# A change to a kernel

A Trainium2 kernel in raw Bass. Each change is traced through the code before it is run; then its result is given, and at the end why.

## The inputs

From the reference program:

~~~python
D_MODEL = 1024
BATCH = 1
SEQ = 512
DEPTH = 2
CHUNK = 64
N_MIXERS = 2
GLA_HEADS = 4
GLA_DK = D_MODEL // 2
GLA_DV = D_MODEL
GLA_DK_HEAD = GLA_DK // GLA_HEADS
GLA_DV_HEAD = GLA_DV // GLA_HEADS
GLA_GATE_RANK = 16
GLA_GATE_TAU = 16.0
GLA_IN_WIDTH = 2 * GLA_DK + 2 * GLA_DV + GLA_GATE_RANK
ATT_HEADS = 16
ATT_HEAD_DIM = D_MODEL // ATT_HEADS
LEFT_CHUNKS = 8
BAND = (LEFT_CHUNKS + 1) * CHUNK
MAX_REL = 128
N_REL = 2 * MAX_REL + 1
D_FF = 4 * D_MODEL
DEEPNORM_ALPHA = (2.0 * DEPTH) ** 0.25
DEEPNORM_BETA = (8.0 * DEPTH) ** -0.25
LN_EPS = 1e-5
RMS_EPS = 1e-6
NEG_INF = -1e30
N_GLA_LAYERS = (DEPTH + 1) // 2
N_ATT_LAYERS = DEPTH // 2
HGRN_HEADS = 4
HGRN_KEY = 128
HGRN_VAL = 128
HGRN_KW = HGRN_HEADS * HGRN_KEY
HGRN_VW = HGRN_HEADS * HGRN_VAL
HGRN_CHUNK = 64
POOL_WINDOWS = (2, 4, 8, 16)
POOL_GROUP = 128
POOL_WIDTH = POOL_GROUP * len(POOL_WINDOWS)
FOX_HEADS = 16
FOX_HEAD_DIM = 64
FOX_WIDTH = FOX_HEADS * FOX_HEAD_DIM
FOX_BLOCK = 128
N_ODD = DEPTH // 2
def setup_inputs(seed=0):
    out = dict(first_inputs(seed))
    for name, value in second_inputs(seed + 1).items():
        if name != "x":
            out[name + "_2"] = value
    return out
def setup_inputs(seed=0):
    import zlib
    import numpy as np
    out = dict(_drawn_inputs(seed))
    spreads = {}
    factors = {'gla_b_gk': 6.422,
     'gla_g_norm': 8.0,
     'att_b_in': 7.44,
     'att_rel_bias': 7.17,
     'norm_g_2': 2.943,
     'ada_b_2': 2.992,
     'hgrn_lb_2': 7.488,
     'hgrn_onorm_g_2': 7.82,
     'pool_scale_2': 8.0,
     'fox_qnorm_g_2': 8.0,
     'fox_knorm_g_2': 8.0}
    for name, (base, spread) in spreads.items():
        noise = np.random.default_rng([zlib.crc32(name.encode()), seed]).standard_normal(out[name].shape)
        drawn = base * np.exp(spread * noise) if base else spread * noise
        out[name] = __import__('jax').numpy.asarray(drawn.astype(out[name].dtype))
    for name, factor in factors.items():
        out[name] = (out[name] * factor).astype(out[name].dtype)
    return out
~~~

## The kernel

This version passes the check below. Parts that the changes do not touch are left out, as marked.

~~~python
from contextlib import ExitStack
import concourse.bass as bass
from concourse import mybir
F32 = mybir.dt.float32
F32R = mybir.dt.float32r
U32 = mybir.dt.uint32
ALU = mybir.AluOpType
ACT = mybir.ActivationFunctionType
AX = mybir.AxisListType.X
P = 128
SEQ = 512
D = 1024
ST = SEQ // P
KT = D // P
COLS = 512
HK = 4
FF = 4 * D
FB = FF // COLS
CH = 64
NC = SEQ // CH
DEPTH = 2
# ... lines 22 to 31 left out
RING = 4
# ... lines 33 to 40 left out
def build(nc, T, out):
    ctx = ExitStack()
    def sb(name, shape, dt=F32, where=None):
        return (where or ctx).enter_context(nc.sbuf_tensor(name, shape, dt))
    def sem(name):
        return ctx.enter_context(nc.semaphore(name))
    with ctx:
        banks = ctx.enter_context(nc.psum_tensor("bank", [P, 8, COLS], F32))
        bank = [banks[:, i, :] for i in range(8)]
# ... lines 50 to 52 left out
        xT = sb("xT", [P, 2, KT, SEQ], F32R, where=x_ctx)
# ... lines 54 to 57 left out
        u32 = sb("u32", [P, 2, SEQ])
        vrow = u32[:, :, :].rearrange("p a b -> p (a b)")[:, 0:NV * P].rearrange("p (t n) -> p t n", n=P)
        cols = sb("cols", [P, NV * P])
        ident = sb("ident", [P, P])
        ones = sb("ones", [P, P])
# ... lines 63 to 67 left out
        csil = sb("csil", [P, 16])
        ctmp = sb("ctmp", [P, 16])
        modcol = sb("modcol", [P, 48])
        scol = sb("scol", [P, KT])
        bcol = sb("bcol", [P, KT])
# ... lines 73 to 87 left out
        def col(name, k=0, n=1):
            return cols[:, ROWS[name] + k:ROWS[name] + k + n]
        base, J = {}, 0
# ... lines 91 to 103 left out
        ADA = [kview(T["w_ada"][l]) for l in range(DEPTH)]
        raw_ld = [sem("raw_ld0"), sem("raw_ld1")]
        hi_made = sem("hi_made")
        lo_made = sem("lo_made")
        lo_part = sem("lo_part")
        w_used = sem("w_used")
        dve_step = sem("dve_step")
        act_step = sem("act_step")
        const_made = sem("const_made")
        def sems(stage, *names):
            return [sem(f"{n}_{stage}") for n in names]
        shared = {n: sem(n) for n in ("tr_done", "u_made", "xT_ready")}
        TS = {}
        for n, _ in PANELS:
# ... lines 118 to 120 left out
            TS[s] = {"k0": KT * len(TS), "tok_ready": sem("tok_ready_" + s), "bank_free": sem("bank_free_" + s), **shared}
        tile_done, tile0, var_made, sd_made = sem("tile_done"), {}, sem("var_made"), sem("sd_made")
# ... lines 123 to 130 left out
        ff_ada_ld, res_done = sems("ff", *[f"ada_ld{i}" for i in range(RING)]), sem("res_done")
# ... lines 132 to 135 left out
        def sp_half(sp, j, slot, src, peel=False):
            if not peel:
                sp.wait_ge(lo_made, j - 1)
            sp.dma_start(raw[:, slot], src).then_inc(raw_ld[slot], 16)
# ... lines 140 to 145 left out
        def sp_panels(sp, name, n, extra=None):
# ... lines 147 to 155 left out
        def act_high(act, q, slot, peel=False):
            act.wait_ge(raw_ld[slot], 16 * q + 16)
            if not peel:
                act.wait_ge(w_used, 2 * q + slot - 1)
# ... lines 160 to 166 left out
        def low_ready(pe, j, k):
            if k < HK - 1:
                pe.wait_ge(lo_part, (HK - 1) * j + k + 1)
            else:
                pe.wait_ge(lo_made, j + 1)
        def first_half(pe, j, kind, free, free_at, ts, before={}):
            for k, t in WAVE:
                if (k, t) in before:
                    before[k, t]()
                if t == 0:
                    low_ready(pe, j, k)
                    pe.wait_ge(ts["bank_free"], k + 1)
                if k == 0:
                    pe.wait_ge(free, free_at + t + 1)
                mm = pe_tile(pe, bank[t][:, :], 0, k, k, t, kind, k == 0, False,
                             (ts["xT_ready"], ts["k0"] + k + 1) if t == 0 else None)
            mm.then_inc(w_used, 1)
        def pe_tile(pe, out_ap, slot, k, kk, t, kind, start, stop, low_x=None):
            for n, (a, b) in enumerate([(0, 0), (0, 1), (1, 0)]):
                if a and low_x:
                    pe.wait_ge(*low_x)
                w = wsp[:, slot, b, k, :]
                if kind == "T":
                    l, r = wsp[:, slot, b, k, t * P:t * P + P], xT[:, a, kk, :]
                else:
                    l, r = xT[:, a, kk, t * P:t * P + P], w
                mm = pe.matmul(out_ap, l, r, start=(start and n == 0), stop=(stop and n == 2))
            return mm
        def pe_panel(pe, j, bk, kind, free, free_at, ts, first, last, between=None):
            if first:
                first_half(pe, j, kind, free, free_at, ts, {(3, 2): between} if between else {})
            for t, h in LAST_FIRST if last else [(t, h) for h in range(1 if first else 0, 2) for t in range(ST)]:
                if h == 0:
                    pe.wait_ge(free, free_at + t + 1)
                for k in range(HK):
                    if t == 0:
                        low_ready(pe, j + h, k)
                        if first:
                            pe.wait_ge(ts["xT_ready"], ts["k0"] + HK + k + 1)
                    mm = pe_tile(pe, bank[bk + t][:, :], h, k, HK * h + k, t, kind, h == 0 and k == 0, h == 1 and k == HK - 1)
                if t == 3:
                    mm.then_inc(w_used, 1)
                elif h == 1:
                    mm.then_inc(tile_done, 1)
        def pe_panels(pe, name, ts, runs, between=None):
            s = TS[ts]
            i0 = 0
            for kind, pairs in runs:
                def pair(i):
                    for b in range(2):
                        pe_panel(pe, base[name] + 4 * i + 2 * b, 4 * b, kind[b], s["bank_free"], 8 * i + 4 * b, s,
                                 b == 0 and isinstance(i, int), b == 1 and kind == "NN", between)
                if pairs > 1:
                    with pe.Fori(i0, i0 + pairs) as i:
# ... lines 221 to 223 left out
                i0 += pairs
        def wait_tile(eng, name, panel, t):
            if t < 3:
                eng.wait_ge(tile_done, tile0[name] + 3 * panel + t + 1)
            else:
                eng.wait_ge(w_used, base[name] + 2 * panel + 2)
        def act_evac(act, name, ts, i, fn):
            for b in range(2):
                act_ahead(act, name, 2 * i + b, 0)
                for t in range(4):
                    if t == 3 and b == 0:
                        act_ahead(act, name, 2 * i, 1)
# ... lines 236 to 249 stand in the diff
                pe.wait_ge(s["tok_ready"], 1 + k // HK)
                if k == 0:
                    pe.wait_ge(mod_made, 4)
                elif k in (2, 3):
                    pe.wait_ge(g_sem["g"], ST + k + 1)
                for t in range(ST):
                    mm = pe.transpose(bank[k][:, t * P:t * P + P], gg[:, t, k * P:k * P + P], ident[:, :])
                mm.then_inc(s["tr_done"], 1)
        def pe_transposes_hgrn(pe, ks):
            s = TS["mid_even_out"]
            for k in ks:
                if k in (0, 3, KT - 1):
                    pe.wait_ge(s["tok_ready"], {0: 1, 3: 2, KT - 1: 3}[k])
                elif k == 2:
                    pe.wait_ge(h_sem["pc"], 4)
                at = k * P - 3 * P if 3 <= k < KT - 1 else COLS + min(k, 3) * P
                for t in range(ST):
                    mm = pe.transpose(bank[k][:, t * P:t * P + P], tok[:, t, at:at + P], ident[:, :])
                mm.then_inc(s["tr_done"], 1)
        def pe_transposes_by_tile(pe, ts, need, ahead, between=None):
# ... lines 270 to 279 left out
            for k in range(KT):
# ... lines 281 to 286 left out
                turn(k, ST - 1).then_inc(s["tr_done"], 1)
        def act_transposed(act, ts, scale, bias, at_half=None):
            s = TS[ts]
            for k in range(KT):
# ... lines 291 to 300 stand in the diff
                    act.wait_ge(s["xT_ready"], s["k0"] + k - 1)
                kw = {}
                if scale is not None:
# ... lines 304 to 311 stand in the diff
            dve.wait_ge(s["bank_free"], k + 1)
            dve.tensor_tensor(xT[:, 1, k], u32[:, k % 2], xT[:, 0, k].bitcast(F32), ALU.subtract)\
               .then_inc(s["xT_ready"], 1)
        def dve_transposed(dve, ts, at_half=None):
            for k in range(KT):
                if k == HK and at_half:
                    at_half()
                dve_split_x(dve, ts, k)
        dcount, acount = [0], [0]
        def dchain(dve, ins):
            ins.then_inc(dve_step, 1)
            dcount[0] += 1
            dve.wait_ge(dve_step, dcount[0])
        def achain(act, ins):
            ins.then_inc(act_step, 1)
            acount[0] += 1
            act.wait_ge(act_step, acount[0])
        def sp_ff(sp, l, ada, rows):
# ... lines 330 to 332 left out
            def ada_tiles(m, ks, peel=False):
                for k in ks:
                    if not (peel and k < RING):
                        sp.wait_ge(s["ada_used"], KT * m + k - RING + 1)
                    if peel and k == RING - 1:
                        sp.wait_ge(hid["xT_ready"], hid["k0"] + KT)
                    sp.dma_start(ada_slot(l, k % RING).rearrange("p (l n) -> p l n", n=w), ada[:, k, :, bass.ds(m * w, w)])\
                      .then_inc(s["ada_ld"][k % RING], 16)
# ... lines 341 to 372 left out
        def pe_ff(pe, l):
            s = FS[f"ff{l}"]
            b = base[f"ff{l}"]
            ts = TS[f"hid_ff{l}"]
            def up(m, peel=False):
# ... lines 378 to 380 left out
                for h in range(1 if peel else 0, 2):
                    for t in range(4):
                        if h == 0:
                            pe.wait_ge(s["sq_done"], 4 * m - 4 + t + 1)
                        for k in range(HK):
                            if t == 0:
                                low_ready(pe, j + h, k)
                            if peel and t == 0:
                                pe.wait_ge(ts["xT_ready"], ts["k0"] + HK * h + k + 1)
                            mm = pe_tile(pe, bank[t][:, :], h, k, HK * h + k, t, "T", h == 0 and k == 0,
                                         h == 1 and k == HK - 1)
                        if h == 1 and t < 3:
                            mm.then_inc(s["ff1_tile"], 1)
                    mm.then_inc(w_used, 1)
# ... lines 395 to 405 left out
            def down(i, peel=False):
                j = b + 4 * i + 4
                pe.wait_ge(s["hT_ready"], 4 * i + 4)
                for n in range(2):
                    for t in range(ST):
# ... lines 411 to 413 left out
                        mm.then_inc(s["ff2_tile"] if t < 3 else w_used, 1)
            def down_pair():
                i, j = FB - 2, b + 4 * FB - 4
                for q, h in enumerate((hT[l], xT)):
                    pe.wait_ge(s["hT_ready"], 4 * (i + q) + 4)
                    for t in range(ST):
# ... lines 420 to 422 left out
                        if t == ST - 1:
                            mm.then_inc(w_used, 1)
                        elif q == 1:
                            mm.then_inc(s["ff2_tile"], 1)
                pe.wait_ge(s["sq_done"], 4 * FB)
                for t in range(ST):
                    for q, h in enumerate((hT[l], xT)):
                        columns = ()
                        if t == 0:
                            if q == 0:
                                pe.wait_ge(s["ada_used"], KT * FB)
# ... lines 434 to 436 left out
                        if t == ST - 1:
                            mm.then_inc(w_used, 1)
# ... lines 439 to 448 left out
            pe.wait_ge(mod_made, (5, 8)[l])
            for r, off in enumerate(mod_rows[l]):
                pe.wait_ge(s["acc_done"], 8 * (FB - 2) + 2 * r + 2)
                pe_modrow(pe, modacc[l], off, ST + 2 * r, mod_done)
            pe.wait_ge(s["acc_done"], 8 * (FB - 2) + 2 * ST)
            if l:
                pe_modcols(pe, modacc[l], range(24, 40), HK - 1, mod_done, at=SEQ - P)
        def act_ff(act, l):
            s = FS[f"ff{l}"]
            b = base[f"ff{l}"]
            def relu(m, t, peel=False):
                if t < 3:
                    act.wait_ge(s["ff1_tile"], 3 * m + t + 1)
                else:
                    act.wait_ge(w_used, b + (2 if peel else 4 * m))
# ... lines 464 to 494 left out
        def dve_ff(dve, l, cb, layers, gate, ln_at, before_pair, affine):
# ... lines 496 to 502 left out
            def residual(t, done):
                dve.tensor_tensor(tok[:, t], tok[:, t], lnrow[l][:, 0:1], ALU.mult).then_inc(res_done, 1)
                dve.wait_ge(res_done, 2 * ST * l + done + 1)
                dve.tensor_tensor(tok[:, t], tok[:, t], lnrow[l][:, 1:2], ALU.add).then_inc(res_done, 1)
# ... lines 507 to 511 left out
            def add(i, n, peel=False):
                c = slice(n * COLS, n * COLS + COLS)
                for t in range(ST):
# ... lines 515 to 517 left out
                    else:
                        dve.wait_ge(w_used, b + 4 * i + 4 + n + 1)
                    if peel:
                        ins = dve.tensor_copy(y, bank[4 + t][:, :])
                    else:
                        dve.wait_ge(s["acc_done"], 8 * i - 8 + 4 * n + t + 1)
                        ins = dve.tensor_tensor(y, bank[4 + t][:, :], y, ALU.add)
                    ins.then_inc(s["acc_done"], 1)
# ... lines 526 to 529 left out
            def add_pair(n, t, settled=False):
                c, m = slice(n * COLS, n * COLS + COLS), ST * n + t
                z = htmp[l][:, t % 2]
                if t < 3:
                    dve.wait_ge(s["ff2_tile"], 6 * (FB - 2) + 3 * n + t + 1)
                else:
                    dve.wait_ge(w_used, b + 4 * FB - 2 + 2 * n)
                y = bank[ST - ST * n + t][:, :]
                if settled:
                    dve.tensor_tensor(z, y, gate[:, c], ALU.mult).then_inc(s["acc_done"], 1)
                    dve.wait_ge(s["acc_done"], 8 * (FB - 2) + m + 1)
                    dchain(dve, dve.tensor_tensor(tok[:, t, c], tok[:, t, c], z, ALU.add))
                else:
                    dve.tensor_tensor(z, y, x[:, t, c], ALU.add).then_inc(s["acc_done"], 1)
                    dve.wait_ge(s["acc_done"], 8 * (FB - 2) + m + 1)
                    dchain(dve, dve.tensor_tensor(z, z, gate[:, c], ALU.mult))
                    dchain(dve, dve.scalar_tensor_tensor(tok[:, t, c], tok[:, t, c], ALPHA, z, ALU.mult, ALU.add))
                dve_statistics(dve, t, n)
            def ada(m, ks):
                acc = modacc[l][:, :].rearrange("p (l n) -> p l n", l=layers)[:, :, bass.ds(m * w, w)]
# ... lines 550 to 556 stand in the diff
                ada(i + 1, range(4, 6))
                add(i, 0, peel)
                ada(i + 1, range(6, 8))
                add(i, 1, peel)
# ... lines 561 to 572 left out
            dve.sem_inc(x_new, 1)
            for i in range(ST + 1, FB - 2):
# ... lines 575 to 587 left out
        def dve_mod_tile(dve, acc, w, k, c, ld, ld_at, used, done):
            dve.wait_ge(ld, ld_at)
            if k == 0:
                ins = dve.tensor_scalar(acc, w, c, None, ALU.mult)
            else:
                dve.wait_ge(used, done)
                ins = dve.scalar_tensor_tensor(acc, w, c, acc, ALU.mult, ALU.add)
            ins.then_inc(used, 1)
        def pe_modcols(pe, acc, blocks, bk, done, wrap=6 * KT, at=0):
            for b in blocks:
                a = b % wrap * P
                mm = pe.matmul(bank[bk][:, at + b:at + b + 1], acc[:, a:a + P], ones[:, 0:1], start=True, stop=True)
            if done:
                mm.then_inc(done, 1)
# ... lines 602 to 615 left out
        def act_normalised(act, name, t, ready):
# ... lines 617 to 619 left out
            for c in halves_of_last(t):
                act.activation(tok[:, t, c], tok[:, t, c], ACT.Identity, scale=rstd[:, t:t + 1], bias=shift[:, t:t + 1]).then_inc(ready, 1)
# ... lines 622 to 655 left out
        def dve_w16_split(dve, pad, done):
            dchain(dve, dve.memset(pad[:, :, :, :].bitcast(F32), 0.0))
            dchain(dve, dve.tensor_copy(pad[:, 0, :, 0:GLA_R], w16[:, :, :]))
            dve.sem_inc(done, 1)
            dve.tensor_tensor(pad[:, 1, :, 0:GLA_R], w16[:, :, :], pad[:, 0, :, 0:GLA_R].bitcast(F32), ALU.subtract)\
               .then_inc(done, 1)
        def dve_residual(dve, l, tiles):
            for t in tiles:
                dchain(dve, dve.tensor_tensor(x[:, t], tok[:, t], lnrow[l][:, 0], ALU.mult))
                ins = dve.tensor_tensor(x[:, t], x[:, t], lnrow[l][:, 1], ALU.add)
                dchain(dve, ins)
            if t == ST - 1:
                dve.sem_inc(x_new, 1)
# ... lines 669 to 677 stand in the diff
        gk = sb("gk", [P, GLA_H, SEQ], where=g_ctx)
        gv = sb("gv", [P, ST, D], where=g_ctx)
        gg = sb("gg", [P, ST, D], where=g_ctx)
        wgk2 = sb("wgk2", [2 * GLA_R, GLA_H * GLA_DK], where=g_ctx)
        ring0 = sb("ring0", [P, RING, COLS], where=g_ctx)
        acc0 = tok[:, :, :].rearrange("p s d -> p (s d)")
# ... lines 684 to 783 left out
        cumd = nc.dram_tensor("cumd", (HEADS, SEQ), F32, kind="Internal").ap()
        x_ld, w16_ld, gk2_ld, gate_ld, ln_ld = (sem(n) for n in ("x_ld", "w16_ld", "gk2_ld", "gate_ld", "ln_ld"))
        vtr_done, cols_made, esil_done = (sem(n) for n in ("vtr_done", "cols_made", "esil_done"))
        ada0_ld = [sem(f"ada0_ld{i}") for i in range(RING)]
        ada0_used = sem("ada0_used")
        mod_done, mod_made, lohi_made, gkT_done = sem("mod_done"), sem("mod_made"), sem("lohi_made"), sem("gkT_done")
        x_new = sem("x_new")
        brow_ld = sem("brow_ld")
        normed = sem("normed")
        out_ready = sem("out_ready")
        RS = {n: {"x": sem(f"x_made_{n}")} for n in ("even_in", "odd_in")}
# ... lines 795 to 803 stand in the diff
        GLA_S, GLA_D, GLA_O, GLA_KV = 0, 2, 4, 6
        GLA_PANEL = (0, 1, 2, 4, 3, 5)
        def gla_kv(n):
# ... lines 807 to 813 left out
        def gla_pe(pe):
            s = g_sem
            free = TS["in_gla_in"]["bank_free"]
            def piece(i):
                seq, (t, h) = 2 + i // 8, PIECE[i % 8]
                if h == 0:
# ... lines 820 to 822 left out
                    elif before // 4 % 2 == 0:
# ... lines 824 to 826 left out
                for k in range(HK):
                    if t == 0:
                        low_ready(pe, base["gla_in"] + 2 * seq + h, k)
                    mm = pe_tile(pe, bank[GLA_D + t % 2][:, :], h, k, HK * h + k, t, "N", h == 0 and k == 0, h == 1 and k == HK - 1)
                if t == 3:
                    mm.then_inc(w_used, 1)
# ... lines 833 to 839 stand in the diff
                        mm = pe.matmul(bank[GLA_S][0:2 * GLA_R, :], lohi[:, k].rearrange("p b r -> p (b r)"), xT[:, a, k, :],
                                       start=(k == 0 and a == 0), stop=(k == KT - 1 and a == 1))
                mm.then_inc(gkT_done, 1)
            def gate_logits(h):
# ... lines 844 to 848 left out
            def turned(h):
# ... lines 850 to 852 left out
                for c in range(ST):
                    mm = pe.transpose(bank[GLA_S][:, c * P:c * P + P], gke[:, h % 2, c * P:c * P + P], ident[:, :])
# ... lines 855 to 863 left out
            def chunk_states(h, part):
# ... lines 865 to 872 left out
                for n in range(4 * part, min(4 * part + 4, NC - 1)):
                    pp = slice((n % 2) * CH, (n % 2) * CH + CH)
# ... lines 875 to 877 left out
            def output(h):
# ... lines 879 to 882 left out
                for c in range(ST):
                    mm = pe.matmul(gla_o(h, c), gAT[:, h % 2, c, :], gv[:, c, h * GLA_DV:h * GLA_DV + GLA_DV], start=True, stop=False,
                                   skip_group_check=True)
                    for n in (2 * c, 2 * c + 1):
                        if n == 0:
                            continue
                        r = slice((n % 2) * CH, (n % 2) * CH + CH)
# ... lines 890 to 911 stand in the diff
                    pe_piece(pe, "gla_in", "in_gla_in", 1, 4, "T", h, t, free, ST)
                if h == 0:
                    gate_logits(0)
                    gate_logits(1)
            for i in range(4 * 8):
# ... lines 917 to 920 left out
                for h, at in enumerate((2, 4, 13, 17)):
                    if i == at:
                        turned(h)
                for h, at in enumerate((3, 5, 15, 20)):
                    if i == at:
                        scores(h)
                for h, at in enumerate((8, 12, 24, 28)):
                    if i in (at, at + 1):
                        chunk_states(h, i - at)
                for h, at in enumerate((11, 18, 27, 30)):
# ... lines 931 to 941 stand in the diff
                    if b == 39:
                        mm.then_inc(mod_done, 1)
                if i == 30:
                    pe.wait_ge(ada0_used, N0)
                    pe.wait_ge(mod_made, 3)
                    pe_modrow(pe, acc0, D, GLA_S, mod_done)
        def gla_act(act):
            s = g_sem
            free = TS["in_gla_in"]["bank_free"]
            def query_key(seq, t):
                if seq == 0 and t == 3:
                    act_ahead(act, "gla_in", seq, 1)
                wait_tile(act, "gla_in", seq, t)
                act.activation((gq, gk)[seq][:, t], bank[4 * seq + t][:, :], ACT.Copy).then_inc(free, 1)
            def evac(i):
# ... lines 957 to 959 left out
                wait_tile(act, "gla_in", seq, t)
# ... lines 961 to 1021 left out
        def gla_dve(dve, modulation):
# ... lines 1023 to 1027 left out
            def gates(h):
# ... lines 1029 to 1035 left out
                dve.tensor_tensor_scan(c, greset, c, 0.0, ALU.mult, ALU.add).then_inc(s["cum"], 1)
# ... lines 1037 to 1057 left out
            def taken(h):
# ... lines 1059 to 1070 left out
                dve.sem_inc(s["at"], 1)
            def states(h, part):
                dve.wait_ge(s["kv"], 2 * h + part + 1)
# ... lines 1074 to 1107 left out
                    dve.tensor_tensor(modcol[:, 24:40], bank[GLA_S][:, 24:40], col("b_ada", 24, 16), ALU.add).then_inc(mod_made, 1)
# ... lines 1109 to 1186 left out
        def pe_slot_piece(pe, name, ts, piece, first_free):
            half, i, number, kind, _, k0, k1, last, _ = piece
# ... lines 1189 to 1202 left out
        V_BANK = (2, 3, 0, 1)
        def pe_piece(pe, name, ts, seq, bk, kind, h, t, free, free_at, order=range(ST)):
# ... lines 1205 to 1247 left out
        def pe_pairs(pe, s, name, out_name, ts, work, qr, kr, v, pr, pt, mask, o_read, columns={}):
# ... lines 1249 to 1467 left out
        def fox_act(act):
            s = f_sem
            free = TS["in_odd_in"]["bank_free"]
            def copied(seq, t):
                wait_tile(act, "odd_in", seq, t)
                src = bank[seq % 2 * 4 + t][:, :]
                dst = tok[:, t, 0:COLS] if seq == 4 else fox_tile(ST * seq + t)
                if seq == 4:
                    src = bank[V_BANK[t]][:, :]
# ... lines 1477 to 1597 left out
        def fox_bias_load(eng, p):
            src = bass.AP(cumd.tensor, 2 * p * SEQ, [[0, P], [SEQ, 2], [1, SEQ]])
# ... lines 1600 to 1792 left out
        def hgrn_dve_bounds(dve):
# ... lines 1794 to 1799 left out
            dve.sem_inc(s["lb"], 1)
# ... lines 1801 to 1806 left out
        def hgrn_dve(dve):
# ... lines 1808 to 1813 left out
            for h in range(4):
                dve.wait_ge(TS["in_even_in"]["bank_free"], KT + ST + h + 1)
                dchain(dve, dve.tensor_scalar(hf[:, h], hf[:, h], omlb[:, h:h + 1], lb[:, h:h + 1], ALU.mult, ALU.add))
                dve.tensor_scalar(hk[:, h], hf[:, h], -1.0, 1.0, ALU.mult, ALU.add).then_inc(s["f"], 1)
            for h in range(4):
                dve.wait_ge(s["logf"], h + 1)
                dve.tensor_tensor_scan(hf[:, h], hreset, hf[:, h], 0.0, ALU.mult, ALU.add).then_inc(s["cum"], 1)
# ... lines 1821 to 1859 left out
            def states(h):
# ... lines 1861 to 1868 left out
                dve.sem_inc(s["state"], 1)
# ... lines 1870 to 1882 left out
            def pool(g):
                u, w, o = hu[:, g], POOLS[g], pools[:, g % 2]
                dve.wait_ge(TS["in_even_in"]["bank_free"], KT + 3 * ST + g + 1)
# ... lines 1886 to 1921 left out
            dve.sem_inc(ready, 1)
# ... lines 1923 to 1929 left out
            dve.sem_inc(ready, 1)
            def last_head():
                written(3)
                dve.wait_ge(s["out"], 16)
                dve.sem_inc(ready, 1)
            dve_transposed(dve, "mid_even_out", last_head)
        def by_two(a):
            return a.rearrange("p (two n) -> p two n", two=2)
        block = ctx.enter_context(nc.Block())
# ... lines 1939 to 1961 stand in the diff
            for r, (gate, piece) in enumerate([(gate1, 2), (gate2, 5)]):
# ... lines 1963 to 1969 stand in the diff
                ada0_tile(g)
            g = 2
            for j in range(2, 12):
# ... lines 1973 to 1979 left out
            sp.wait_ge(TS["mid_gla_out"]["xT_ready"], TS["mid_gla_out"]["k0"] + KT)
            sp_lnrow(sp, 0, 0)
            sp_ff(sp, 0, ADA[1].unsqueeze(2), [T["b_ada"][1, i * D:i * D + D] for i in (2, 5)])
# ... lines 1983 to 1996 left out
            sp.dma_start(pw[:, :, :], T["pool_w_2"][0].rearrange("g c d -> c g d")).then_inc(h_sem["pw"], 16)
            sp_panels(sp, "even_out", 2)
            sp.wait_ge(TS["mid_even_out"]["xT_ready"], TS["mid_even_out"]["k0"] + KT)
            sp.dma_start(fbf[:, :], T["fox_b_f_2"][0].unsqueeze(1)).then_inc(f_sem["bf"], 16)
            sp.dma_start(w16[:, :, :], W["odd_in"][:, :, 4 * D:4 * D + HEADS]).then_inc(w16_ld, 16)
# ... lines 2002 to 2016 left out
        def _(pool):
            def made(ins):
                ins.then_inc(const_made, 1)
# ... lines 2020 to 2050 left out
            def low(i, slot):
                pool.wait_ge(hi_made, 2 * i + slot + 1)
                for k in range(HK):
                    ins = pool.tensor_tensor(wsp[:, slot, 1, k], raw[:, slot, k], wsp[:, slot, 0, k].bitcast(F32), ALU.subtract)
                    ins.then_inc(lo_part if k < HK - 1 else lo_made, 1)
# ... lines 2056 to 2059 left out
        scale_at = lambda k: scol[:, k:k + 1]
        bias_at = lambda k: bcol[:, k:k + 1]
        @block.scalar
        def _(act):
            act.preload_act_table_set(LN_EXP)
            act.wait_ge(vtr_done, 1)
            act.activation(cols[:, :], bank[0][:, 0:NV * P], ACT.Copy).then_inc(cols_made, 1)
            act.wait_ge(cols_made, 1)
# ... lines 2068 to 2074 stand in the diff
            act_transposed(act, "mid_gla_out", lambda k: col("gla_g_norm", k), None)
            act_out(act, "gla_out")
            act_normalised_tiles(act, "gla_out", TS["hid_ff0"]["tok_ready"], base["gla_out"] // 2 + 2)
            act_transposed(act, "hid_ff0", scale_at, bias_at, lambda: act_high(act, base["ff0"] // 2, 1))
# ... lines 2079 to 2109 left out
        @block.tensor
        def _(pe):
            pe.wait_ge(vec_ld, 16)
            pe.wait_ge(const_made, 3)
# ... lines 2114 to 2126 stand in the diff
            pe_transposes_by_tile(pe, "hid_ff0", 2, KT - 1)
            pe_ff(pe, 0)
            pe.wait_ge(const_made, NCONST)
            pe_transposes_by_tile(pe, "in_att_in", 1, HK, lambda: pe.wait_ge(mod_made, 6))
# ... lines 2131 to 2134 left out
            pe_transposes_by_tile(pe, "in_even_in", 1, HK - 1, lambda: pe.wait_ge(mod_made, 9))
# ... lines 2136 to 2141 left out
            pe_out(pe, f_sem, "odd_out")
        @block.vector
        def _(dve):
            dve.wait_ge(esil_done, 1)
# ... lines 2146 to 2173 stand in the diff
            dve.sem_inc(lohi_made, 1)
            dve.tensor_tensor(lohi[:, :, 1, :], w16[:, :, :], lohi[:, :, 0, :].bitcast(F32), ALU.subtract).then_inc(lohi_made, 1)
            def modulation(tiles):
# ... lines 2177 to 2183 stand in the diff
                for n in range(2):
                    for t in range(ST):
                        wait_tile(dve, name, n, t)
                        dve_mix(dve, t, n, bank[4 * n + t][:, :], gate)
            def next_columns(at, bk, bias, done, off=0):
                c = slice(at, at + 16)
                dve.wait_ge(mod_done, done)
                dchain(dve, dve.tensor_tensor(modcol[:, c], bank[bk][:, off + at:off + at + 16], bias, ALU.add))
            def next_rows(l, one, done):
                dve.wait_ge(brow_ld, 32 * l + 32)
                for r, gate in enumerate((gate1, gate2)):
                    dve.wait_ge(mod_done, done + r)
                    for n in range(2):
                        c = slice(n * COLS, n * COLS + COLS)
                        dchain(dve, dve.scalar_tensor_tensor(gate[:, c], bank[4 + 2 * r + n][:, :], one, brow[l][:, r, c], ALU.add, ALU.add))
                dve.sem_inc(mod_made, 1)
            def rms_fold(l):
                dchain(dve, dve.tensor_scalar(ctmp[:, 0:8], modcol[:, 24 * l + 8:24 * l + 16], 1.0, None, ALU.add))
# ... lines 2202 to 2205 left out
            dve.sem_inc(ready, 1)
# ... lines 2207 to 2211 left out
            def before_pair0():
                next_columns(0, ST, col("b_ada", 48, 16), 5)
                dve_fold(dve, 0, 1, 0, 8)
                dve.sem_inc(mod_made, 1)
# ... lines 2216 to 2224 left out
            dve.sem_inc(mod_made, 1)
# ... lines 2226 to 2228 left out
            def before_pair1():
                next_columns(0, ST, col("ada_b_2", 0, 16), 9)
                rms_fold(0)
                dve.sem_inc(mod_made, 1)
# ... lines 2233 to 2241 left out
            dve.sem_inc(x_new, 1)
# ... lines 2243 to 2245 left out
            def gated(name, gate, new, halves):
                for n in range(2):
                    for t in range(ST):
# ... lines 2249 to 2251 left out
                        ins = dve.tensor_tensor(x[:, t, c], x[:, t, c], tok[:, t, c], ALU.add)
                        if n == 1 or halves:
                            ins.then_inc(new, 1)
            gated("even_out", gate1, RS["odd_in"]["x"], False)
            dve.sem_inc(x_new, 1)
# ... lines 2257 to 2295 left out
~~~

## The check

Each version is built for the chip and then run in the instruction-level simulator with its race detector on. The run must end, and the outputs must be finite and agree with the reference within bounds. A version can fail by a data race, a semaphore race, a deadlock, NaN or inf, wrong values, a read of memory that it has not written, or a refusal by the build. The simulator fills memory that was never written with NaN and refuses most reads of bytes that still belong to an earlier tile.

## Change 1, to the kernel above

~~~diff
--- before.py
+++ after.py
@@ -236,14 +236,17 @@
                     wait_tile(act, name, 2 * i + b, t)
                     fn(b, t, bank[4 * b + t]).then_inc(TS[ts]["bank_free"], 1)
             act_ahead(act, name, 2 * i + 1, 1)
-        def pe_turn_x(pe, k):
-            for t in range(ST):
-                mm = pe.transpose(bank[k][:, t * P:t * P + P], x[:, t, k * P:k * P + P], ident[:, :])
-            mm.then_inc(TS["in_gla_in"]["tr_done"], 1)
-        def pe_second_columns(pe):
-            pe.wait_ge(ada0_used, 2 * KT)
-            pe.wait_ge(lohi_made, 1)
-            pe_modcols(pe, acc0, [b + HK for b in FIRST_COLS], KT - 1, mod_done)
+        def pe_first_x(pe, g):
+            pe.wait_ge(x_ld, 16 * g + 16)
+            for k in (2 * g, 2 * g + 1):
+                if k >= 2:
+                    pe.wait_ge(TS["in_gla_in"]["bank_free"], k - 1)
+                for t in range(ST):
+                    mm = pe.transpose(bank[X_BANK + k % 2][:, t * P:t * P + P], x[:, t, k * P:k * P + P], ident[:, :])
+                mm.then_inc(TS["in_gla_in"]["tr_done"], 1)
+        def pe_first_columns(pe, g):
+            pe.wait_ge(ada0_used, KT * (g + 1))
+            pe_modcols(pe, acc0, [2 * g, 2 * g + 1, KT + 2 * g, KT + 2 * g + 1], KT - 1, vtr_done if g < HK - 1 else mod_done)
         def pe_transposes_gla(pe):
             s = TS["mid_gla_out"]
             for k in range(KT):
@@ -291,10 +294,10 @@
                 if k == HK and at_half:
                     at_half()
                 act.wait_ge(s["tr_done"], s["k0"] + k + 1)
-                if ts == "in_gla_in" and k == 0:
-                    act.wait_ge(lohi_made, 1)
-                elif ts == "in_gla_in" and k == HK:
-                    act.wait_ge(mod_made, 1)
+                src = bank[k]
+                if ts == "in_gla_in":
+                    src = bank[X_BANK + k % 2]
+                    act.wait_ge(lohi_made, k // 2 + 1)
                 elif ts == "hid_ff1" and k == 0:
                     act.wait_ge(mod_made, 7)
                 if k >= 2:
@@ -304,8 +307,8 @@
                     kw["scale"] = scale(k)
                 if bias is not None:
                     kw["bias"] = bias(k)
-                act.activation(u32[:, k % 2], bank[k][:, :], ACT.Identity, **kw).then_inc(s["u_made"], 1)
-                act.activation(xT[:, 0, k], bank[k][:, :], ACT.Identity, **kw).then_inc(s["bank_free"], 1)
+                act.activation(u32[:, k % 2], src[:, :], ACT.Identity, **kw).then_inc(s["u_made"], 1)
+                act.activation(xT[:, 0, k], src[:, :], ACT.Identity, **kw).then_inc(s["bank_free"], 1)
         def dve_split_x(dve, ts, k):
             s = TS[ts]
             dve.wait_ge(s["u_made"], s["k0"] + k + 1)
@@ -550,7 +553,7 @@
                 for k in ks:
                     t = ada_slot(l, k % RING).rearrange("p (l n) -> p l n", n=w)
                     dve_mod_tile(dve, acc, t, k, csil[:, cb + k:cb + k + 1], s["ada_ld"][k % RING],
-                                 16 * (KT // RING * (FB * l + m) + k // RING + 1), s["ada_used"], KT * m + k)
+                                 16 * (4 + KT // RING * (FB * l + m) + k // RING + 1), s["ada_used"], KT * m + k)
             def step(i, peel=False):
                 ada(i + 1, range(0, 4))
                 square(i + 1)
@@ -669,9 +672,11 @@
         def sp_lnrow(sp, l, i):
             for r, n in enumerate(("ln_g", "ln_b")):
                 sp.dma_start(lnrow[l][:, r], T[n][l, i, :].partition_broadcast(P)).then_inc(ln_ld, 16)
+        GROUP = D // 4
+        X_BANK, SUM_BANK = 4, 6
         ada_ring, modacc, hT, h32, htmp, lnrow, brow = {}, {}, {}, {}, {}, {}, {}
         s_ctx = ExitStack()
-        ring_s = sb("ring_s", [P, KT, 2, COLS], where=s_ctx)
+        ring_s = sb("ring_s", [P, 2, KT, 2, GROUP], where=s_ctx)
         s_ctx.close()
         g_ctx = ExitStack()
         gq = sb("gq", [P, GLA_H, SEQ], where=g_ctx)
@@ -795,9 +800,7 @@
         st_out = sem("st_out")
         g_sem = {n: sem("gla_" + n) for n in ("gkT", "pre", "la", "softplus", "cum", "exps", "dl", "edl", "qk", "ke", "a",
                                               "keT", "keTs", "at", "kv", "state", "o", "ss", "out", "sg", "g")}
-        N0 = 10 * KT
-        FIRST_LOADS = ((0, 1, 2), (3, 4), (5, 6), (7,))
-        FIRST_COLS = (0, 1, 2, 3, 8, 9, 10, 11)
+        N0 = 12 * KT
         mod_rows = [(2 * D, 5 * D), (2 * D, 5 * D)]
         NCONST = 11 + max(POOLS) + 3 * len(LEVELS)
         PIECE = ((0, 0), (1, 0), (0, 1), (1, 1), (2, 0), (3, 0), (2, 1), (3, 1))
@@ -833,7 +836,7 @@
                 elif h == 1:
                     mm.then_inc(tile_done, 1)
             def low_rank():
-                pe.wait_ge(lohi_made, 3)
+                pe.wait_ge(lohi_made, 6)
                 pe.wait_ge(free, KT + 1)
                 for k in range(KT):
                     for a in range(2):
@@ -890,22 +893,20 @@
                         mm = pe.matmul(gla_o(h, c)[r, :], gq[:, h, n * CH:n * CH + CH], gst[:, n, :], start=False,
                                        stop=True, skip_group_check=True)
                 mm.then_inc(s["o"], 1)
-            def second_x():
-                pe.wait_ge(x_ld, 32)
-                for k in range(HK, KT - 2):
-                    pe_turn_x(pe, k)
             ts = TS["in_gla_in"]
-            first_half(pe, base["gla_in"], "T", free, 0, ts,
-                       {(1, 0): second_x, (2, 0): lambda: pe_turn_x(pe, KT - 2), (3, 1): lambda: pe_second_columns(pe)})
-            pe.wait_ge(mod_made, 1)
-            pe_turn_x(pe, KT - 1)
-            for k in range(HK):
-                low_ready(pe, base["gla_in"] + 1, k)
-                pe.wait_ge(ts["xT_ready"], ts["k0"] + HK + k + 1)
+            for k in range(KT):
+                low_ready(pe, base["gla_in"] + k // HK, k % HK)
+                pe.wait_ge(free, k + 1)
                 for t in range(ST):
-                    mm = pe_tile(pe, bank[t][:, :], 1, k, HK + k, t, "T", False, k == HK - 1)
-                    if k == HK - 1:
-                        mm.then_inc(tile_done if t < ST - 1 else w_used, 1)
+                    mm = pe_tile(pe, bank[t][:, :], k // HK, k % HK, k, t, "T", k == 0, k == KT - 1,
+                                 (ts["xT_ready"], ts["k0"] + k + 1) if t == 0 else None)
+                    if k == KT - 1 and t < ST - 1:
+                        mm.then_inc(tile_done, 1)
+                if k % HK == HK - 1:
+                    mm.then_inc(w_used, 1)
+                if k % 2 == 0 and k < KT - 2:
+                    pe_first_x(pe, k // 2 + 1)
+                    pe_first_columns(pe, k // 2 + 1)
             low_rank()
             for h in range(2):
                 for t in range(ST):
@@ -931,11 +932,11 @@
                     if i == at:
                         output(h)
                 if i == 22:
-                    pe.wait_ge(ada0_used, 4 * KT)
+                    pe.wait_ge(ada0_used, 6 * KT)
                     pe.wait_ge(s["at"], GLA_H)
                     pe_modrow(pe, acc0, 2 * D, GLA_S, mod_done)
                 if i == 23:
-                    pe.wait_ge(ada0_used, 8 * KT)
+                    pe.wait_ge(ada0_used, 10 * KT)
                     pe.wait_ge(mod_made, 2)
                 for b in COLUMNS_AT.get(i, ()):
                     mm = pe.matmul(bank[GLA_S][:, b:b + 1], acc0[:, b % (ST * KT) * P:b % (ST * KT) * P + P], ones[:, 0:1], start=True, stop=True)
@@ -1939,23 +1940,30 @@
         @block.sync
         def _(sp):
             sp.dma_start(vrow[:, :, :], T["vec_rows"].rearrange("(t p) n -> p t n", p=P)).then_inc(vec_ld, 16)
-            def x_columns(part):
-                c = slice(part * COLS, part * COLS + COLS)
+            def x_columns(g):
+                if g:
+                    sp.wait_ge(x_ld, 16 * g)
+                c = slice(g * GROUP, g * GROUP + GROUP)
                 sp.dma_start(x[:, :, c], T["x"][0].rearrange("(s p) d -> p s d", p=P)[:, :, c]).then_inc(x_ld, 16)
             def first_weights(part):
                 sp_half(sp, part, part, W["gla_in"][:, HK * part:HK * part + HK, 0:COLS], peel=True)
-            for part in range(2):
-                for i, ks in enumerate(FIRST_LOADS):
-                    if part:
-                        sp.wait_ge(ada0_used, ks[-1] + 1)
-                    for k in ks:
-                        sp.dma_start(ring_s[:, k], by_two(ADA[0][:, k, 0:2 * D])[:, :, part * COLS:part * COLS + COLS])\
-                          .then_inc(ada0_ld[i], 16)
-                    if i == 0:
-                        if part:
-                            sp.wait_ge(x_ld, 16)
-                        x_columns(part)
-                first_weights(part)
+            def first_tiles(g, pairs):
+                for i in pairs:
+                    if g >= 2:
+                        sp.wait_ge(ada0_used, KT * (g - 2) + 2 * i + 2)
+                    for k in (2 * i, 2 * i + 1):
+                        sp.dma_start(ring_s[:, g % 2, k], by_two(ADA[0][:, k, 0:2 * D])[:, :, g * GROUP:g * GROUP + GROUP])\
+                          .then_inc((ada0_ld, ff_ada_ld)[g % 2][i], 16)
+            first_tiles(0, range(2))
+            x_columns(0)
+            first_weights(0)
+            first_tiles(0, range(2, HK))
+            first_tiles(1, range(HK))
+            x_columns(1)
+            first_weights(1)
+            for g in range(2, HK):
+                first_tiles(g, range(HK))
+                x_columns(g)
             sp.dma_start(w16[:, :, :], W["gla_in"][:, :, 6 * COLS:6 * COLS + GLA_R]).then_inc(w16_ld, 16)
             for b in range(2):
                 sp.dma_start(wgk2[b * GLA_R:b * GLA_R + GLA_R, :], T["gla_w_gk2"][0]).then_inc(gk2_ld, 16)
@@ -1963,7 +1971,7 @@
                 sp.dma_start(gate[:, :], T["b_ada"][0, piece * D:piece * D + D].partition_broadcast(P)).then_inc(gate_ld, 16)
             w = W["gla_in"]
             def ada0_tile(g):
-                sp.wait_ge(ada0_used, 2 * KT + g - RING + 1)
+                sp.wait_ge(ada0_used, 4 * KT + g - RING + 1)
                 at = 2 * D + g // KT * COLS
                 sp.dma_start(ring0[:, g % RING], ADA[0][:, g % KT, at:at + COLS]).then_inc(ada0_ld[g % RING], 16)
             for g in range(2):
@@ -2068,7 +2076,6 @@
             act.activation(ctmp[:, :], col("c", 0, 16), ACT.Exp, scale=-1.0).then_inc(esil_done, 1)
             act_high(act, 0, 0, peel=True)
             def second_weights():
-                act.wait_ge(ada0_used, 2 * KT - 1)
                 act_high(act, 0, 1, peel=True)
             act_transposed(act, "in_gla_in", scale_at, bias_at, second_weights)
             gla_act(act)
@@ -2114,13 +2121,9 @@
             for t in range(NV):
                 mm = pe.transpose(bank[0][:, t * P:t * P + P], vrow[:, t, :], ident[:, :])
             mm.then_inc(vtr_done, 1)
-            pe.wait_ge(x_ld, 16)
             pe.wait_ge(cols_made, 1)
-            pe.wait_ge(ada0_used, 4)
-            for k in range(HK):
-                pe_turn_x(pe, k)
-            pe.wait_ge(ada0_used, KT)
-            pe_modcols(pe, acc0, FIRST_COLS, KT - 1, vtr_done)
+            pe_first_x(pe, 0)
+            pe_first_columns(pe, 0)
             gla_pe(pe)
             pe_transposes_gla(pe)
             pe_panels(pe, "gla_out", "mid_gla_out", [("NN", 1)])
@@ -2146,28 +2149,33 @@
             dchain(dve, dve.tensor_scalar(ctmp[:, :], ctmp[:, :], 1.0, None, ALU.add))
             dchain(dve, dve.reciprocal(ctmp[:, :], ctmp[:, :]))
             dchain(dve, dve.tensor_tensor(csil[:, :], ctmp[:, :], col("c", 0, 16), ALU.mult))
-            def first_tile(g):
-                part, k = g // KT, g % KT
-                i = [k in ks for ks in FIRST_LOADS].index(True)
-                dve_mod_tile(dve, by_two(acc0[:, 0:2 * D])[:, :, part * COLS:part * COLS + COLS], ring_s[:, k], k,
-                             csil[:, k:k + 1], ada0_ld[i], 16 * (part + 1) * len(FIRST_LOADS[i]), ada0_used, g)
-            def first_sums(part, sem, n, made):
-                dve.wait_ge(sem, n)
-                sums, c = bank[KT - 1], HK * part
-                dchain(dve, dve.tensor_tensor(bcol[:, c:c + HK], sums[:, c:c + HK], col("b_ada", c, HK), ALU.add))
-                dchain(dve, dve.tensor_tensor(ctmp[:, 0:HK], sums[:, KT + c:KT + c + HK], col("b_ada", KT + c, HK), ALU.add))
-                dchain(dve, dve.tensor_tensor(scol[:, c:c + HK], ctmp[:, 0:HK], ones[:, c:c + HK], ALU.add))
-                dve.sem_inc(made, 1)
-            for g in range(KT):
-                first_tile(g)
-            first_sums(0, vtr_done, 2, lohi_made)
-            for k in range(HK):
-                first_tile(KT + k)
-                dve_split_x(dve, "in_gla_in", k)
-            for g in range(KT + HK, 2 * KT):
-                first_tile(g)
-            first_sums(1, mod_done, 1, mod_made)
-            for k in range(HK, KT):
+            def first_tile(g, k):
+                acc = by_two(acc0[:, 0:2 * D])[:, :, g * GROUP:g * GROUP + GROUP]
+                sums, w, c = by_two(bank[SUM_BANK][:, :]), ring_s[:, g % 2, k], csil[:, k:k + 1]
+                dve.wait_ge((ada0_ld, ff_ada_ld)[g % 2][k // 2], 32 * (g // 2) + 32)
+                if k == 0:
+                    ins = dve.tensor_scalar(sums, w, c, None, ALU.mult)
+                else:
+                    dve.wait_ge(ada0_used, KT * g + k)
+                    ins = dve.scalar_tensor_tensor(sums if k < KT - 1 else acc, w, c, sums, ALU.mult, ALU.add)
+                ins.then_inc(ada0_used, 1)
+            def first_sums(g):
+                dve.wait_ge(*((vtr_done, g + 2) if g < HK - 1 else (mod_done, 1)))
+                sums, c = bank[KT - 1], 2 * g
+                dchain(dve, dve.tensor_tensor(bcol[:, c:c + 2], sums[:, c:c + 2], col("b_ada", c, 2), ALU.add))
+                dchain(dve, dve.tensor_tensor(ctmp[:, 0:2], sums[:, KT + c:KT + c + 2], col("b_ada", KT + c, 2), ALU.add))
+                dchain(dve, dve.tensor_tensor(scol[:, c:c + 2], ctmp[:, 0:2], ones[:, c:c + 2], ALU.add))
+                dve.sem_inc(lohi_made, 1)
+            for g in range(HK):
+                for k in range(KT):
+                    first_tile(g, k)
+                    if g and k == 2:
+                        dve_split_x(dve, "in_gla_in", 2 * g - 2)
+                    elif g and k == 4:
+                        dve_split_x(dve, "in_gla_in", 2 * g - 1)
+                first_sums(g)
+            dve.sem_inc(mod_made, 1)
+            for k in range(KT - 2, KT):
                 dve_split_x(dve, "in_gla_in", k)
             dve.wait_ge(w16_ld, 16)
             dchain(dve, dve.tensor_copy(lohi[:, :, 0, :], w16[:, :, :]))
@@ -2177,7 +2185,7 @@
                 for g in tiles:
                     at = (2 * D + g // KT * COLS) % (ST * D)
                     dve_mod_tile(dve, acc0[:, at:at + COLS], ring0[:, g % RING], g % KT, csil[:, g % KT:g % KT + 1], ada0_ld[g % RING],
-                                 16 * (2 * len(FIRST_LOADS[g % RING]) + g // RING + 1), ada0_used, 2 * KT + g)
+                                 16 * (4 + g // RING + 1), ada0_used, 4 * KT + g)
             gla_dve(dve, modulation)
             dve_transposed(dve, "mid_gla_out")
             def y_and_statistics(name, gate):
~~~

### Trace

1. Hunks in order.
- `pe_first_x(g)`/`pe_first_columns(g)` replace `pe_turn_x`/`pe_second_columns`: banks 4 and 5 for x, bank 7 for column sums; `x_ld`, `bank_free`, `tr_done`, `ada0_used`, `vtr_done`, `mod_done`.
- `act_transposed`: source `bank[X_BANK + k % 2]`, wait `lohi_made >= k // 2 + 1`.
- `dve_ff.ada`: 4 more counts of 16 on `ada_ld`.
- `GROUP` = 256, `SUM_BANK` = 6, `ring_s` becomes [P,2,8,2,256].
- `N0` = 96; `low_rank` waits `lohi_made` 6.
- The first PE panel becomes one loop over k = 0..7 in banks 0..3.
- The waits at i = 22 and 23 become 48 and 80.
- SP: first loads by group, with new ring waits; `ada0_tile` waits 32 + g - 3.
- ACT: `second_weights` loses its `ada0_used` wait.
- PE prologue and DVE prologue: new `first_tile` and `first_sums`; modulation offsets 4 and 4*KT.

2. X transposes. `pe.wait_ge(x_ld, 16 * g + 16)`; SP issues `x_columns(g)` only after `x_ld >= 16 * g`, so each value names one complete load. For k >= 2 the wait is `bank_free >= k - 1`. Bank 4 + k % 2 was last used by k - 2, whose second ACT read brings `bank_free` to k - 1. For k = 2: 1; for k = 7: 6. ACT reads the same parity after `tr_done >= k + 1`. PE cannot overwrite a bank that ACT still reads.

3. Are scale and bias ready? ACT at k waits `lohi_made >= k//2 + 1`. `first_sums(g)` writes `bcol` and `scol` columns 2g and 2g+1 through `dchain`, then increments `lohi_made` to g + 1. k = 0,1 need 1; k = 6,7 need 4. The pairs match.

4. Column sums in bank 7. `first_tile(g, 7)` writes `acc` at columns 256g.. of both 1024-wide halves. Blocks 2g, 2g+1, 8+2g, 8+2g+1 start at exactly those columns. PE waits `ada0_used >= 8(g+1)`. It raises `vtr_done` from 1 to 2, 3, 4 for g = 0, 1, 2, and `mod_done` to 1 for g = 3; DVE waits `vtr_done` 2, 3, 4, then `mod_done` 1. Can PE write bank 7 for g + 1 while DVE reads it for g? PE needs all eight tiles of g + 1, which DVE issues after the chained reads of `first_sums(g)`. Each output is one matmul with `start=True`, so cleared written bits harm nothing.

5. Running sum in bank 6. k = 0 writes `sums`; k = 1..6 read and write it; k = 7 reads it and writes `acc`. Operands: `w` in SBUF, `sums` as the sole PSUM tensor input, `csil` as pointer scalar, fp32 output. The Trainium skill's PSUM page lets VectorE write 4-byte types and take one PSUM tensor input, so these are legal. Shapes are [P,2,256] throughout. k >= 1 waits `ada0_used >= 8g + k`, which orders the read after write. k = 0 has no such wait: could it overwrite `sums` before tile (g-1, 7) has read them? Between them stands the wait in `first_sums(g-1)`, met only by a PE matmul that itself waited for `ada0_used >= 8g`. Closed.

6. Ring loads. Group g uses slot g % 2 and semaphore i = k // 2 of `ada0_ld` (even) or `ff_ada_ld` (odd). The two DMAs of a pair give 32, and DVE waits for the full 32, then 64 for the next group in that slot. Could group 2's increments satisfy group 0's wait? SP issues group 2's pair i only after `ada0_used >= 2i + 2`, past DVE's wait and read of that pair; for group 3 the value is 8 + 2i + 2. Both memory reuse and counts are ordered. After four groups each of the eight semaphores stands at 64, which matches `16 * (4 + ...)` in modulation and in `dve_ff`.

7. PE loop and deadlock. k = 0 needs `free` 1 and `xT_ready` 1; the split of x 0 is in DVE group 1 after its tile 2, which depends only on loads. After k = 0 come `pe_first_x(1)` (`bank_free` 1, 2) and `pe_first_columns(1)` (16 tiles; DVE also passes split 1, needing ACT k = 1, whose transpose is already issued). k = 2 needs ACT 2, hence `lohi_made` 2, produced by those columns; its split is in group 2. After k = 2, columns(2) needs split 3, which uses transposes from `pe_first_x(1)`. k = 4 needs ACT 4 after `second_weights`, whose raw half SP issued before group 2; then `pe_first_x(3)` waits `bank_free` 5 and 6, served by transposes 4 and 5. k = 6 and 7 need `lohi_made` 4, and columns(3) was issued after k = 4. No cycle forms. ACT's reuse of `u32` waits `xT_ready >= k - 1`; at k = 6 that is split 4, in group 3.

8. Accumulation of the first panel. For each t, `start` is true at k = 0 and `stop` at k = 7, in banks 0..3. Other starts meanwhile are in banks 4, 5 and 7, so no bits of an open group are cleared. `low_x` at t = 0 orders the low part for all t. `w_used` rises at k = 3 and k = 7 with the t = 3 matmul; `tile_done` rises for t = 0..2 at k = 7. Counts are as `wait_tile` expects. Bank 0 was freed by the retained `cols_made` wait.

9. Second panel in banks 4..7. Does anything still read them? `low_rank` comes first and waits `free >= 9`, past both ACT reads of banks 4 and 5 for all eight k, and `lohi_made >= 6`: four from `first_sums`, two from the `lohi` writes. These lie after DVE's last use of banks 6 and 7. Closed.

10. `ring_s` memory: 2*8*2*256*4 = 32 KiB, the old size, under gq, gk and gv (8 + 8 + 16 KiB). ACT writes gq only once a k = 7 tile finished, which needs split 7, after every `first_tile`. `ring0` lies beyond gg. The removed ACT wait guarded `raw` or `wsp` against nothing printed; `act_high` still waits `raw_ld[1]`.

11. Modulation counts: 32 first tiles plus 64 give 96 = `N0`; 48 and 80 are the old 32 and 64 shifted by 16. `mod_made` still receives one increment before 2. Hidden waits on `vtr_done`, `lohi_made` or `x_ld` are not printed and decide nothing here.

12. The riskiest new access is the DVE sum kept in bank 6 across groups; the `first_sums` wait and `low_rank`'s `lohi_made` 6 close it. No printed line leaves a fault, so the forecast is that the version passes.

Verdict before the run: it passes the check (chance of passing: 85 in 100).

### Result

The version passed the check.

## Why change 1 passed

A near version deadlocked:

~~~text
DeadlockException: Deadlock detected!
simulate(): machine quiescent with 36 timeline(s) still parked — deadlock:
  core 0 I-1156: parked on SemWait { wait: SyncWait { sync_type: semaphore, id: 129, ant_name: Some("tile_done"), wait_mode: sem_ge_imm, wait_value: Some(16), wait_reg: None }, receive_overhead_ns: 8 }
  core 0 I-11817: parked on SemWait { wait: SyncWait { sync_type: semaphore, id: 166, ant_name: Some("mod_done"), wait_mode: sem_ge_imm, wait_value: Some(2), wait_reg: None }, receive_overhead_ns: 7 }
[cut]
~~~

From that version to this one:

~~~diff
--- before.py
+++ after.py
@@ -247,5 +247,5 @@
         def pe_first_columns(pe, g):
             pe.wait_ge(ada0_used, KT * (g + 1))
-            pe_modcols(pe, acc0, [2 * g, 2 * g + 1, KT + 2 * g, KT + 2 * g + 1], KT - 1, vtr_done)
+            pe_modcols(pe, acc0, [2 * g, 2 * g + 1, KT + 2 * g, KT + 2 * g + 1], KT - 1, vtr_done if g < HK - 1 else mod_done)
         def pe_transposes_gla(pe):
             s = TS["mid_gla_out"]
@@ -2161,5 +2161,5 @@
                 ins.then_inc(ada0_used, 1)
             def first_sums(g):
-                dve.wait_ge(vtr_done, g + 2)
+                dve.wait_ge(*((vtr_done, g + 2) if g < HK - 1 else (mod_done, 1)))
                 sums, c = bank[KT - 1], 2 * g
                 dchain(dve, dve.tensor_tensor(bcol[:, c:c + 2], sums[:, c:c + 2], col("b_ada", c, 2), ALU.add))
~~~

The easiest break is the count on `mod_done`. The removed `pe_second_columns` gave it exactly one increment before the GLA loop. Its replacement `pe_first_columns` runs four times, so the choice `vtr_done if g < HK - 1 else mod_done` must hand over one increment, at g = 3. Then `vtr_done` goes 1 to 4 and `mod_done` becomes 1. `first_sums` waits on the same pair: `vtr_done` 2, 3 and 4, then `mod_done` 1.

Later thresholds, such as `next_columns(0, ST, col("b_ada", 48, 16), 5)`, are absolute and were not changed. The deciding rule comes from the code: a semaphore's later absolute waits hold only if its earlier increments keep their number.

The near version sent all four increments to `vtr_done`. Its own first phase still matched, up to `vtr_done` 5, but `mod_done` stayed one short. The message shows a wait for `mod_done` 2 parked. The likely chain is that the row sum at `i == 22` raised it only to 1, so its left-out waiter could not reach the `mod_made` increment. PE then stopped at `pe.wait_ge(mod_made, 2)` at `i == 23`, and the `tile_done` 16 wait starved behind PE. The printed part of the message does not show the `mod_made` wait. A chip run is not run.

The trace in hindsight. The forecast was right. Step 4 decided it by matching the increments, `mod_done` to 1 for g = 3 included. No step followed `mod_done` to its unchanged later waits; that is the count the near version broke.

Step 7 is false where it says the split of x 0 follows a tile "which depends only on loads". Tile 2 of group 1 comes after `first_sums(0)`, which waits `vtr_done` 2 from PE's `pe_first_columns(0)`. That call stands in the PE prologue, so no cycle forms.

Step 11's dismissal of hidden waits rested on left-out lines. The pass settles, for the simulated run, that they caused no failure.

To carry over. When a change replaces a block that increments a semaphore, recount that semaphore's total against every unchanged absolute wait further on, not only against the new waits beside it.
